# A change to a kernel

A Trainium2 kernel in Tile. Each change is traced through the code before it is run; then its result is given, and at the end why.

## The inputs

From the reference program:

~~~python
D_MODEL = 1024
BATCH = 1
SEQ = 1024
DEPTH = 1
D_MIX = D_MODEL
D_A = D_MIX // 2
D_B = D_MIX - D_A
N_HEADS_A = 4
HEAD_DIM_A = D_A // N_HEADS_A
CHUNK = 128
N_GROUPS_B = 4
GROUP_DIM_B = D_B // N_GROUPS_B
D_IN = 3 * D_A + 2 * D_B
EPS = 1e-6
kernel_name = "hybrid_gmlp_fnet_encoder_layer"
_first_inputs = setup_inputs
_narrow_inputs = setup_inputs
_drawn_inputs = setup_inputs
def setup_inputs(seed: int = 0) -> dict:
    key = jax.random.key(seed)
    ks = jax.random.split(key, 16)
    f32 = jnp.float32
    x = jax.random.normal(ks[0], (BATCH, SEQ, D_MODEL), f32)
    pre_g = 1.0 + 0.02 * jax.random.normal(ks[1], (DEPTH, D_MODEL), f32)
    post_g = 1.0 + 0.02 * jax.random.normal(ks[2], (DEPTH, D_MODEL), f32)
    w_in = jax.random.normal(ks[3], (DEPTH, D_MODEL, D_IN), f32) * D_MODEL ** -0.5
    ln_g = 1.0 + 0.02 * jax.random.normal(ks[4], (DEPTH, D_A), f32)
    ln_b = 0.02 * jax.random.normal(ks[5], (DEPTH, D_A), f32)
    w_s = jax.random.normal(ks[6], (DEPTH, N_HEADS_A, CHUNK, CHUNK), f32) * CHUNK ** -0.5
    b_s = 0.02 * jax.random.normal(ks[7], (DEPTH, N_HEADS_A, CHUNK), f32)
    w_f = jax.random.normal(ks[8], (DEPTH, N_GROUPS_B, GROUP_DIM_B, GROUP_DIM_B), f32) * GROUP_DIM_B ** -0.5
    b_f = 0.02 * jax.random.normal(ks[9], (DEPTH, N_GROUPS_B, GROUP_DIM_B), f32)
    w_out = jax.random.normal(ks[10], (DEPTH, D_MIX, D_MODEL), f32) * D_MIX ** -0.5
    return {"x": x, "pre_g": pre_g, "post_g": post_g, "w_in": w_in,
            "ln_g": ln_g, "ln_b": ln_b, "w_s": w_s, "b_s": b_s,
            "w_f": w_f, "b_f": b_f, "w_out": w_out}
def setup_inputs(seed=0):
    import zlib
    import numpy as np
    out = dict(_first_inputs(seed))
    spreads = {}
    factors = {}
    for name, (base, spread) in spreads.items():
        noise = np.random.default_rng([zlib.crc32(name.encode()), seed]).standard_normal(out[name].shape)
        drawn = base * np.exp(spread * noise) if base else spread * noise
        out[name] = __import__('jax').numpy.asarray(drawn.astype(out[name].dtype))
    for name, factor in factors.items():
        out[name] = (out[name] * factor).astype(out[name].dtype)
    return out
def setup_inputs(seed=0):
    out = dict(_narrow_inputs(seed))
    wider = {'post_g': 4.42, 'ln_g': 7.21, 'ln_b': 6.11, 'b_s': 6.78, 'b_f': 4.28}
    for name, times in wider.items():
        mean = out[name].mean()
        out[name] = (mean + times * (out[name] - mean)).astype(out[name].dtype)
    return out
def setup_inputs(seed=0):
    import zlib
    import numpy as np
    out = dict(_drawn_inputs(seed))
    spreads = {}
    factors = {}
    for name, (base, spread) in spreads.items():
        noise = np.random.default_rng([zlib.crc32(name.encode()), seed]).standard_normal(out[name].shape)
        drawn = base * np.exp(spread * noise) if base else spread * noise
        out[name] = __import__('jax').numpy.asarray(drawn.astype(out[name].dtype))
    for name, factor in factors.items():
        out[name] = (out[name] * factor).astype(out[name].dtype)
    return out
~~~

## The kernel

This version passes the check below.

~~~python
from contextlib import ExitStack
import concourse.bass as bass
import concourse.tile as tile
from concourse import mybir
from concourse.masks import make_identity
from concourse._compat import with_exitstack
F32 = mybir.dt.float32
F32R = mybir.dt.float32r
AF = mybir.ActivationFunctionType
ALU = mybir.AluOpType
PE = mybir.EngineType.PE
P = 128
S = 1024
D = 1024
KT = D // P
EPS = 1e-6
WARM = 8
LOAD_HALF = 1
FOLD_AT = (0, 1, 3, 4, 5, 7, 8, 10)
WZ_AT = (2, 6)
GATE_AT = (2, 4, 6, 8)
Z_AT = (3, 5, 6, 7, 9, 10, 12, 13)
DFT_AT = (14, 15, 16, 17)
FOURIER_AT = (16, 17, 18, 20)
RSQRT2 = 0.7071067811865476
@with_exitstack
def encoder_layer_kernel(
    ctx: ExitStack,
    tc: tile.TileContext,
    x0: bass.AP,
    xT: bass.AP,
    x: bass.AP,
    w_nat: bass.AP,
    w_fea: bass.AP,
    w_out: bass.AP,
    w_sT: bass.AP,
    w_f: bass.AP,
    b_s: bass.AP,
    post_g: bass.AP,
    dft: bass.AP,
    out: bass.AP,
):
    nc = tc.nc
    big = ctx.enter_context(tc.tile_pool(name="big", bufs=1))
    con = ctx.enter_context(tc.tile_pool(name="con", bufs=1))
    sm = ctx.enter_context(tc.tile_pool(name="sm", bufs=4))
    ps = ctx.enter_context(tc.tile_pool(name="ps", bufs=8, space=bass.MemoryType.PSUM))
    NS = 40
    def slot(name, shape=(P, 1024), dt=F32):
        return big.tile(list(shape), dt, tag="S", name=name, bufs=NS)
    tmp = raw_slot = slot
    def quad(name, shape, dt=F32):
        return big.tile(list(shape), dt, tag="Q", name=name, bufs=2)
    def bank(name):
        return ps.tile([P, 512], F32, tag="ps", name=name)
    def split(src, hi, lo, hi_on_act=True):
        if hi_on_act:
            nc.scalar.copy(hi, src)
        else:
            nc.vector.tensor_copy(hi, src)
        nc.vector.tensor_tensor(lo, src, hi.bitcast(F32), op=ALU.subtract)
    def mm3(o, lh, ll, rh, rl, start, stop, **kw):
        nc.tensor.matmul(o, lh, rh, start=start, stop=False, **kw)
        nc.tensor.matmul(o, lh, rl, start=False, stop=False, **kw)
        nc.tensor.matmul(o, ll, rh, start=False, stop=stop, **kw)
    head = slot("head")
    wv0 = raw_slot("wv0")
    head0 = con.tile([P, 276], F32, name="head0")
    vec_sb = head0[:, 0:20]
    nc.sync.dma_start(head0, x0[:, 0:276])
    nc.sync.dma_start(wv0[:, 0:512], w_nat[1, 0])
    nc.sync.dma_start(head[:, 256:1024], x0[:, 276:1044])
    pre_g, ln_g, b_f, ln_b = (vec_sb[:, a:b] for a, b in ((0, 8), (8, 12), (12, 16), (16, 20)))
    ones = con.tile([P, P], F32, name="ones")
    nc.vector.memset(ones, 1.0)
    ones_r = con.tile([P, P], F32R, name="ones_r")
    nc.scalar.copy(ones_r, ones)
    expo = con.tile([P, 8], F32, name="expo")
    nc.gpsimd.memset(expo, -0.5)
    eps = con.tile([P, 1], F32, name="eps")
    nc.gpsimd.memset(eps, EPS)
    ident = con.tile([P, P], F32, name="ident")
    make_identity(nc, ident)
    def rsqrt(dst, src):
        nc.gpsimd.tensor_tensor(dst, src, expo[:, 0:src.shape[1]], op=ALU.pow)
    pe_order = tc.manual_schedule(engines={PE})
    ctx.enter_context(pe_order)
    warm = bank("warm")
    for i in range(WARM):
        nc.tensor.matmul(warm[:, 0:P], ones, ones, start=True, stop=True)
    halves = [slice(0, 512), slice(512, 1024)]
    hh, hl, wv = [], [], []
    sq = tmp("sq")
    xs = {}
    def square(kt):
        if kt == 0:
            nc.scalar.activation(sq[:, 0:256], head0[:, 20:276], AF.Square)
            nc.scalar.activation(sq[:, 256:1024], head[:, 256:1024], AF.Square)
        else:
            sq1 = tmp(f"sq{kt}")
            nc.scalar.activation(sq1, xs[kt], AF.Square)
            nc.vector.tensor_tensor(sq, sq, sq1, op=ALU.add)
    wvh = quad("wvh", (P, 8, 512), F32R)
    for kt in range(KT):
        if kt == 0:
            xr, pg = head, pre_g[:, 0:1]
        else:
            xr = raw_slot(f"xr{kt}")
            nc.sync.dma_start(xr, xT[kt - 1])
            pg = pre_g[:, kt:kt + 1]
        if kt % 2 == 0:
            wr = wv0 if kt == 0 else raw_slot(f"wv{kt}")
            wv.append((wvh[:, kt:kt + 2], slot(f"wvl{kt}", (P, 2, 512), F32R)))
        wrv = wr.rearrange("p (k n) -> p k n", k=2)[:, kt % 2]
        wh, wl = (t[:, kt % 2] for t in wv[-1])
        if kt > 0:
            nc.sync.dma_start(wrv, w_nat[1, kt])
        h = slot(f"hh{kt}", dt=F32R)
        l = slot(f"hl{kt}", dt=F32R)
        hh.append(h)
        hl.append(l)
        if kt == 0:
            split(wrv, wh, wl, hi_on_act=False)
        for sl in ([slice(0, 256), slice(256, 640), slice(640, 1024)] if kt == 0 else [slice(0, 1024)]):
            src = head0[:, 20:276] if kt == 0 and sl.start == 0 else xr[:, sl]
            nc.scalar.activation(h[:, sl], src, AF.Copy, scale=pg)
            nc.vector.scalar_tensor_tensor(l[:, sl], src, pg, h[:, sl].bitcast(F32), op0=ALU.mult, op1=ALU.subtract)
        if kt > 0:
            split(wrv, wh, wl)
        if kt > 0:
            square(kt - 1)
        xs[kt] = xr
    square(KT - 1)
    sqh = tmp("sqh", dt=F32R)
    sql = tmp("sql", dt=F32R)
    split(sq, sqh, sql)
    def chunk(t, c):
        return t[:, c * P:(c + 1) * P]
    def row_sum(o, hi, lo, sl):
        nc.tensor.matmul(o, ones_r, hi[:, sl], start=True, stop=False)
        nc.tensor.matmul(o, ones_r, lo[:, sl], start=False, stop=True)
    rcol = con.tile([P, 8], F32, name="rcol")
    msq = con.tile([P, 8], F32, name="msq")
    R = slot("R")
    Rq = [sm.tile([P, 512], F32, tag="t", name=f"Rq{i}", bufs=4) for i in range(2)]
    def stat_rows(i):
        prow = bank(f"prow{i}")
        row_sum(prow, sqh, sql, halves[i])
        nc.scalar.copy(Rq[i], prow)
    def diagonal(o, t, scale):
        nc.vector.scalar_tensor_tensor(sm.tile([P, P], F32, name="junk", bufs=1), t, scale, ident, op0=ALU.mult, op1=ALU.mult, accum_out=o)
    def stat_finish():
        for i in range(8):
            diagonal(msq[:, i:i + 1], chunk(Rq[i // 4], i % 4), 1.0 / D)
        nc.vector.tensor_scalar_add(msq, msq, EPS)
        rsqrt(rcol, msq)
    def rstd_row():
        for i, sl in enumerate(halves):
            r = R[:, sl]
            nc.scalar.activation(r, Rq[i], AF.Abs_reciprocal_sqrt, bias=eps, scale=1.0 / D)
            t = sm.tile([P, 512], F32, tag="t", name=f"newton{i}", bufs=4)
            nc.vector.tensor_tensor(t, r, r, op=ALU.mult)
            nc.vector.scalar_tensor_tensor(t, Rq[i], D * EPS, t, op0=ALU.add, op1=ALU.mult)
            nc.vector.tensor_scalar(t, t, -0.5 / D, 1.5, op0=ALU.mult, op1=ALU.add)
            nc.vector.tensor_tensor(r, r, t, op=ALU.mult)
    v = quad("v", (P, 8, 512))
    def v_finish(c, pv):
        vt = v[:, c]
        nc.scalar.activation(vt, pv, AF.Gelu, scale=rcol[:, c:c + 1])
        st = sm.tile([P, 6], F32, name="st")
        nc.vector.bn_stats(st, vt)
        mv = sm.tile([P, 2], F32, name="mv")
        nc.vector.bn_aggr(mv, st)
        ve = sm.tile([P, 1], F32, name="ve")
        nc.vector.tensor_scalar_add(ve, mv[:, 1:2], EPS)
        rs = sm.tile([P, 1], F32, name="rs")
        rsqrt(rs, ve)
        nb = sm.tile([P, 1], F32, name="nb")
        nc.vector.scalar_tensor_tensor(nb, mv[:, 0:1], -1.0, rs, op0=ALU.mult, op1=ALU.mult)
        nc.scalar.activation(vt, vt, AF.Identity, scale=rs, bias=nb)
    def v_step(pv, c, kt):
        wh, wl = (t[:, kt % 2] for t in wv[kt // 2])
        mm3(pv, chunk(hh[kt], c), chunk(hl[kt], c), wh, wl, kt == 0, kt == KT - 1)
    wz = []
    acc = con.tile([P, 260], F32, name="acc")
    h512 = con.tile([P, KT], F32, name="h512")
    def wz_load(i):
        wr = raw_slot(f"wz{i}")
        wrv = wr.rearrange("p (k n) -> p k n", k=2)
        nc.sync.dma_start(wrv, w_nat[0, 2 * i:2 * i + 2].rearrange("k p n -> p k n"))
        fw = tmp(f"fw{i}", (P, 2, 512))
        w4 = wrv.rearrange("p k (g c) -> p k g c", g=4)
        e4 = fw[:, :, 0:260].rearrange("p k (g c) -> p k g c", g=4)
        o4 = fw[:, :, 260:512].rearrange("p k (g c) -> p k g c", g=4)
        a, b = w4[:, :, :, 1:64], w4[:, :, :, 127:64:-1]
        nc.vector.tensor_tensor(e4[:, :, :, 1:64], a, b, op=ALU.add)
        nc.vector.tensor_tensor(o4, a, b, op=ALU.subtract)
        nc.vector.tensor_copy(e4[:, :, :, 0:65:64], w4[:, :, :, 0:65:64])
        for k in range(2):
            kt = 2 * i + k
            h5 = h512[:, kt:kt + 1]
            nc.vector.tensor_tensor(h5, hh[kt].bitcast(F32)[:, 512:513], hl[kt].bitcast(F32)[:, 512:513], op=ALU.add)
            if kt == 0:
                nc.vector.tensor_scalar_mul(acc, fw[:, k, 0:260], h5)
            else:
                nc.vector.scalar_tensor_tensor(acc, fw[:, k, 0:260], h5, acc, op0=ALU.mult, op1=ALU.add)
        t = slot(f"wzh{i}", (P, 2, 512), F32R), slot(f"wzl{i}", (P, 2, 512), F32R)
        split(fw, *t)
        wz.append(t)
    wsTb = slot("wsTb", (P, 2, 512))
    ws_sb, Tb = wsTb[:, 0], wsTb[:, 1]
    wfcs = slot("wfcs")
    wf_sb, cs_sb = wfcs[:, 0:512], wfcs[:, 512:641]
    def const_load():
        nc.sync.dma_start(ws_sb, w_sT)
        nc.sync.dma_start(Tb, b_s.broadcast_to([P, 512]))
        nc.sync.dma_start(cs_sb, dft[:, 780:909])
        nc.sync.dma_start(wf_sb, w_f)
    def feature_load(f):
        wr = raw_slot(f"wf{f}r")
        nc.sync.dma_start(wr, w_fea[f])
        wh = slot(f"wf{f}h", dt=F32R)
        wl = slot(f"wf{f}l", dt=F32R)
        split(wr, wh, wl)
        return wh, wl
    pvs = [bank(f"pv{c}") for c in range(7)]
    for cs in (range(2), range(2, 5), range(5, 7)):
        for term in range(3):
            for c in cs:
                nc.tensor.matmul(pvs[c], chunk((hl if term == 2 else hh)[0], c), wv[0][term == 1][:, 0], start=term == 0, stop=False)
    for kt in range(1, KT):
        for c in range(7):
            v_step(pvs[c], c, kt)
            if kt == KT - 1:
                v_finish(c, pvs[c])
            if (kt, c) in ((5, 6), (6, 2)):
                stat_rows(kt - 5)
        if kt == 6:
            stat_finish()
            rstd_row()
            wq = [feature_load(0)]
            wz_load(0)
            const_load()
            wq.append(feature_load(1))
            wz_load(1)
    pv = bank("pv7")
    for kt in range(KT):
        v_step(pv, 7, kt)
    v_finish(7, pv)
    pz = []
    folds = {}
    def z_fold(kt):
        hs = tmp(f"hs{kt}")
        nc.sync.dma_start(hs, xT[kt - 1] if kt else x0[:, 20:1044])
        nc.vector.scalar_tensor_tensor(hs, hs, pre_g[:, kt:kt + 1], R, op0=ALU.mult, op1=ALU.mult)
        sd = tmp(f"sd{kt}", (P, 2, 4, P))
        hv = hs.rearrange("p (b a) -> p a b", a=8)
        for i, op in enumerate((ALU.add, ALU.subtract)):
            nc.vector.tensor_tensor(sd[:, i, 1:4], hv[:, 1:4], hv[:, 7:4:-1, ::-1], op=op)
            nc.vector.tensor_tensor(sd[:, i, 0, 1:P], hs[:, 4:512:4], hs[:, 1020:512:-4], op=op)
            nc.vector.tensor_copy(sd[:, i, 0, 0:1], hs[:, 0:1])
        folds[kt] = tmp(f"fh{kt}", (P, 2, 4, P), F32R), tmp(f"fl{kt}", (P, 2, 4, P), F32R)
        split(sd, *folds[kt])
    def z_step(kt):
        if kt == 0:
            pz.extend(bank(f"pz{t}") for t in range(4))
        fh, fl = folds[kt]
        wh, wl = (t[:, kt % 2] for t in wz[kt // 2])
        for t in range(4):
            for i, cs in enumerate((slice(0, 260), slice(260, 512))):
                for j, (l, r) in enumerate(((fh, wh), (fh, wl), (fl, wh))):
                    nc.tensor.matmul(pz[t][:, cs], l[:, i, t], r[:, cs], start=kt == 0 and i == 0 and j == 0, stop=kt == KT - 1 and i == 1 and j == 2, skip_group_check=True)
    z = []
    def z_evac():
        nc.vector.tensor_scalar_mul(acc, acc, R[:, 512:513])
        zu = slot("zu", (P, 2, 4, P), F32R)
        zr = [slot(f"zr{i}", (P, 2, 4, P)) for i in range(2)]
        z.extend([zu, zr[0][:, 0], zr[0][:, 1], zr[1][:, 0]])
        for t in range(4):
            for cs, c0, c1 in ((slice(0, 260), 0, 65), (slice(260, 512), 65, P)):
                pv = pz[t][:, cs].rearrange("p (g c) -> p g c", g=4)
                if t == 0:
                    split(pv, zu[:, 0, :, c0:c1], zu[:, 1, :, c0:c1])
                else:
                    nc.scalar.copy(z[t][:, :, c0:c1], pv)
    Z = []
    def dft_group(g):
        H = tmp(f"H{g}", (P, 10, 65))
        T = tmp(f"T{g}", (P, 10, 65))
        Zm = tmp(f"Zm{g}", (P, 8, 65))
        pa, pb = bank(f"pa{g}"), bank(f"pb{g}")
        def mm(o, lhsT, c0, c1, first, last):
            nc.tensor.matmul(o, lhsT, dft_sb[:, c0:c1], start=first, stop=last, skip_group_check=True)
        zu = z[0]
        mm3(pa[:, 0:260], zu[:, 0, g], zu[:, 1, g], du[:, 0], du[:, 1], True, False, skip_group_check=True)
        mm(pa[0:65, 0:260].rearrange("p (m r k) -> p m r k", m=2, r=2)[:, :, 0], acc[:, g * 65:g * 65 + 65], 650, 780, False, False)
        mm(pa[:, 260:390], z[2][:, g], 390, 520, False, True)
        mm(pb[:, 0:130], z[1][:, g], 260, 390, True, False)
        mm(pb[:, 130:260], z[3][:, g], 520, 650, False, True)
        nc.scalar.copy(H[:, 0:6], pa[:, 0:390].rearrange("p (a k) -> p a k", a=6))
        nc.scalar.copy(H[:, 6:10], pb[:, 0:260].rearrange("p (a k) -> p a k", a=4))
        def tt(o, a, b, op):
            nc.vector.tensor_tensor(o, a, b, op=op)
        def stt(o, n, c, e):
            nc.vector.scalar_tensor_tensor(o, n, c, e, op0=ALU.mult, op1=ALU.add)
        tt(T[:, 0:2], H[:, 6:8], H[:, 8:10], ALU.add)
        tt(T[:, 2:4], H[:, 6:8], H[:, 8:10], ALU.subtract)
        h, t, q = H[64:P], T[64:P], Zm[64:P]
        tt(t[:, 4:6], h[:, 1:4:2], h[:, 5:3:-1], ALU.add)
        tt(t[:, 6:8], h[:, 1:4:2], h[:, 5:3:-1], ALU.subtract)
        tt(t[:, 8], t[:, 3], t[:, 0], ALU.add)
        tt(t[:, 9], t[:, 3], t[:, 0], ALU.subtract)
        tt(q[:, 0:7:6], t[:, 4:8:2], t[:, 1:3], ALU.add)
        tt(q[:, 4:1:-2], t[:, 4:8:2], t[:, 1:3], ALU.subtract)
        stt(q[:, 7:0:-6], t[:, 8:10], RSQRT2, t[:, 5:8:2])
        stt(q[:, 3:6:2], t[:, 8:10], -RSQRT2, t[:, 5:8:2])
        h, t, q = H[0:65], T[0:65], Zm[0:65]
        tt(t[:, 4:6], h[:, 0:3:2], h[:, 4:6], ALU.add)
        tt(t[:, 6:8], h[:, 0:3:2], h[:, 4:6], ALU.subtract)
        tt(t[:, 8], t[:, 1], t[:, 2], ALU.add)
        tt(t[:, 9], t[:, 1], t[:, 2], ALU.subtract)
        tt(q[:, 0:3:2], t[:, 4:8:2], t[:, 0:4:3], ALU.add)
        tt(q[:, 4:7:2], t[:, 4:8:2], t[:, 0:4:3], ALU.subtract)
        stt(q[:, 1:4:2], t[:, 8:10], RSQRT2, t[:, 5:8:2])
        stt(q[:, 5:8:2], t[:, 8:10], -RSQRT2, t[:, 5:8:2])
        zs = slot(f"Z{g}", (P, 2, 8, 65), F32R)
        split(Zm, zs[:, 0], zs[:, 1])
        Z.append(zs)
    cw = {}
    def channel_split():
        wfs = slot("wfs", (P, 2, 512), F32R)
        css = slot("css", (P, 2, P), F32R)
        split(wf_sb, wfs[:, 0], wfs[:, 1])
        split(cs_sb[:, 0:P], css[:, 0], css[:, 1])
        split(dft_sb[:, 0:260], du[:, 0], du[:, 1])
        cw["w"], cw["c"] = wfs, css
    def channel_dft():
        ch = slot("cwh", (P, 2, 512), F32R)
        cl = slot("cwl", (P, 2, 512), F32R)
        pc = bank("pc")
        mm3(pc, cw["c"][:, 0], cw["c"][:, 1], cw["w"][:, 0], cw["w"][:, 1], True, True)
        split(pc, ch[:, 0], cl[:, 0])
        for t in (ch, cl):
            nc.vector.tensor_scalar_mul(t[:, 1], t[:, 0].bitcast(F32), cs_sb[:, 128:129])
        cw["m"] = ch, cl
    def gate_bias():
        pt = bank("pt")
        row_sum(pt, wss[:, 0], wss[:, 1], slice(0, 512))
        for hd in range(4):
            sl = slice(hd * P, (hd + 1) * P)
            nc.vector.scalar_tensor_tensor(Tb[:, sl], pt[:, sl], ln_b[:, hd:hd + 1], Tb[:, sl], op0=ALU.mult, op1=ALU.add)
    wss = slot("wss", (P, 2, 512), F32R)
    split(ws_sb, wss[:, 0], wss[:, 1])
    def feature_tile(f, epilogue):
        wh, wl = wq[f]
        for half, sl in enumerate(halves):
            pf = bank(f"pf{f}{half}")
            for kt in range(KT):
                ks = slice(kt * P, (kt + 1) * P)
                mm3(pf, wh[:, ks], wl[:, ks], hh[kt][:, sl], hl[kt][:, sl], kt == 0, kt == KT - 1)
            if 2 * f + half in FOURIER_AT:
                fourier_group(FOURIER_AT.index(2 * f + half))
            epilogue(half, sl, pf)
            if half == LOAD_HALF and f + 2 < 12:
                wq.append(feature_load(f + 2))
            after(2 * f + half)
    Bf = []
    def fourier_group(g):
        if g == 0:
            Bf.append(quad("mixB", (P, 4, S)))
        Bg = Bf[0][:, g].rearrange("p (k n) -> p k n", k=8)
        gs = slice(g * P, (g + 1) * P)
        ch, cl = cw["m"]
        for half in range(2):
            ks = slice(half * 4, half * 4 + 4)
            po = [bank(f"po{g}{half}{i}") for i in range(2)]
            for i in range(2):
                mm3(po[i][:, 0:260], ch[:, i, gs], cl[:, i, gs], Z[g][:, 0, ks], Z[g][:, 1, ks], True, True)
            p0, p1 = (p[:, 0:260].rearrange("p (k n) -> p k n", k=4) for p in po)
            nc.scalar.activation(Bg[:, ks, 0:65], p0, AF.Identity, bias=b_f[:, g:g + 1])
            lo = 4 - half * 4
            rev = Bg[:, lo:lo + 4, 127:64:-1][:, ::-1, :]
            nc.vector.tensor_scalar_add(rev, p1[:, :, 1:64], b_f[:, g:g + 1])
    U = quad("mixA", (P, 4, S))
    def gate_head(hd):
        hs = slice(hd * P, (hd + 1) * P)
        tb = Tb[:, hs].unsqueeze(1).broadcast_to([P, 4, P])
        for half, sl in enumerate(halves):
            pg = bank(f"pg{hd}{half}")
            for i in range(4):
                c = half * 4 + i
                nc.tensor.matmul(pg[:, i * P:(i + 1) * P], v[:, c, hs], ws_sb[:, hs], start=i == 0, stop=i == 3, skip_group_check=True)
            t = sm.tile([P, 512], F32, tag="t", name="gate", bufs=4)
            nc.vector.scalar_tensor_tensor(t.rearrange("p (c n) -> p c n", c=4), pg.rearrange("p (c n) -> p c n", c=4), ln_g[:, hd:hd + 1], tb, op0=ALU.mult, op1=ALU.add)
            nc.vector.tensor_tensor(U[:, hd, sl], U[:, hd, sl], t, op=ALU.mult)
    def u_epilogue(f):
        def run(half, sl, pf):
            t = sm.tile([P, 512], F32, tag="t", name="t", bufs=4)
            nc.vector.tensor_tensor(t, pf, R[:, sl], op=ALU.mult)
            nc.scalar.activation(U[:, f, sl], t, AF.Gelu)
        return run
    def g_epilogue(src):
        def run(half, sl, pf):
            t = sm.tile([P, 512], F32, tag="t", name="t", bufs=4)
            nc.vector.tensor_tensor(t, pf, R[:, sl], op=ALU.mult)
            nc.scalar.activation(t, t, AF.Silu)
            m = src()[:, sl]
            nc.vector.tensor_tensor(m, t, m, op=ALU.mult)
        return run
    gate_at = GATE_AT
    z_at = Z_AT
    dft_sb = slot("dft_sb", (P, 780))
    du = slot("du", (P, 2, 260), F32R)
    def after(i):
        if i == gate_at[0]:
            gate_bias()
        for kt in range(KT):
            if FOLD_AT[kt] == i:
                z_fold(kt)
        for j in range(2):
            if WZ_AT[j] == i:
                wz_load(2 + j)
        if i in gate_at:
            gate_head(gate_at.index(i))
        if i in z_at:
            kt = z_at.index(i)
            z_step(kt)
        if i == 9:
            nc.sync.dma_start(dft_sb, dft[:, 0:780])
            channel_split()
        if i == z_at[-1]:
            channel_dft()
            z_evac()
        if i in DFT_AT:
            dft_group(DFT_AT.index(i))
    for f in range(4):
        feature_tile(f, u_epilogue(f))
    for f in range(4, 8):
        feature_tile(f, g_epilogue(lambda f=f: U[:, f - 4]))
    W = {}
    def quarter(q, i):
        r, c = {"11": (0, 0), "12": (0, 1), "21": (1, 0), "22": (1, 1)}[q]
        k = 4 * r + 2 * i
        return w_out[k:k + 2, :, c * 512:(c + 1) * 512].rearrange("k p n -> p k n")
    def w_split(key, i, src):
        h = slot(f"wo{key}{i}h", (P, 2, 512), F32R)
        l = slot(f"wo{key}{i}l", (P, 2, 512), F32R)
        split(src, h, l)
        W[key, i] = h, l
    raw = {}
    def w_high(key):
        for i in range(2):
            W[key, i] = slot(f"wo{key}{i}h", (P, 2, 512), F32R), slot(f"wo{key}{i}l", (P, 2, 512), F32R)
            nc.scalar.copy(W[key, i][0], raw[key, i])
    def w_low(key, i):
        h, l = W[key, i]
        nc.vector.tensor_tensor(l, raw[key, i], h.bitcast(F32), op=ALU.subtract)
    def w_raw(key, i):
        raw[key, i] = slot(f"wo{key}{i}", (P, 2, 512))
        nc.sync.dma_start(raw[key, i], quarter(key, i))
    def w_load(key, i):
        w_raw(key, i)
        w_split(key, i, raw[key, i])
    def w_sum(key, i, base, add):
        t = raw.pop((base, i))
        if (add, i) in raw:
            nc.vector.tensor_tensor(t, t, raw[add, i], op=ALU.add)
        else:
            nc.gpsimd.dma_start(t, quarter(add, i), accum_op=ALU.add)
        raw[key, i] = t
    mixB = lambda: Bf[0]
    def block(m, c):
        return m[:, :, c * P:(c + 1) * P]
    def comb_tile(name):
        return slot(name, (P, 2, 4, P), F32R)
    def plain_ops(c):
        out = []
        for n, m in (("a", U), ("b", mixB())):
            t = comb_tile(f"pl{n}{c}")
            split(block(m, c), t[:, 0], t[:, 1])
            out.append(t)
        return out
    sums_of = {}
    def operand(g, key):
        A11, A12, A21, A22 = (block(m, 2 * g + j) for j in range(2) for m in (U, mixB()))
        first = {"q1": A11, "p2": A12, "q4": A22}
        parts = {"q5": ("s1", A21, A22), "q6": ("s2", A11, "s1"), "q7": ("s3", A21, A11), "q3": ("s4", A12, "s2")}
        t = comb_tile(f"c{key}{g}")
        if key in parts:
            n, l, r = parts[key]
            src = sums_of[g, n] = sm.tile([P, 4, P], F32, tag="t", name=n, bufs=4)
            nc.vector.tensor_tensor(src, l, sums_of[g, r] if isinstance(r, str) else r, op=ALU.subtract)
        else:
            src = first[key]
        if key == "q4":
            nc.scalar.activation(t[:, 0], src, AF.Copy, scale=-1.0)
            yield t
            nc.vector.scalar_tensor_tensor(t[:, 1], src, -1.0, t[:, 0].bitcast(F32), op0=ALU.mult, op1=ALU.subtract)
        else:
            nc.scalar.copy(t[:, 0], src)
            yield t
            nc.vector.tensor_tensor(t[:, 1], src, t[:, 0].bitcast(F32), op=ALU.subtract)
        yield
    FULL = ("q1", "q5", "q6", "p2", "q7", "q3", "q4")
    ORDER = [(g, k) for g in range(1, 4) for k in FULL]
    WITH = {"q1": "11", "q5": "T1", "q6": "T2", "p2": "21", "q7": "T3", "q3": "22", "q4": "T4"}
    def product(o, t, key, start, stop, lo=0, hi=512):
        for e in range(4):
            wh, wl = (w[:, e % 2, lo:hi] for w in W[key, e // 2])
            mm3(o, t[:, 0, e], t[:, 1, e], wh, wl, start and e == 0, stop and e == 3, skip_group_check=True)
    for f in range(8, 12):
        feature_tile(f, g_epilogue(lambda f=f: Bf[0][:, f - 8]))
        if f < 10:
            for key in ("11", "21"):
                w_load(key, f - 8)
                del raw[key, f - 8]
        elif f == 10:
            for key in ("12", "22"):
                for i in range(2):
                    w_raw(key, i)
            for i in range(2):
                w_split("12", i, raw["12", i])
    x_t = x.rearrange("(c p) d -> c p d", c=8)
    out_t = out.rearrange("(c p) d -> c p d", c=8)
    xin, yt, ssq, part = {}, {}, {}, {}
    pg_sb = slot("pg_sb")
    DIRECT = 1, 6, 7
    def x_load(c):
        if c not in DIRECT:
            return
        xin[c] = slot(f"x{c}")
        nc.sync.dma_start(xin[c], x_t[c])
    due = []
    ready = {}
    def y_part(c, n, src, lo, hi, outs=()):
        w = hi - lo
        j = len(ready.setdefault(c, []))
        ready[c].append((src, lo, hi))
        if j == 0:
            ssq[c] = sm.tile([P, 4], F32, name="ssq")
            part[c] = sm.tile([P, 1], F32, name="part")
        jk = sm.tile([P, 512], F32, tag="t", name="jk", bufs=4)
        nc.scalar.activation(jk[:, 0:w], src, AF.Square, accum_out=ssq[c][:, j:j + 1])
        nc.vector.tensor_scalar_add(part[c], ssq[c][:, j:j + 1], D * EPS if j == 0 else part[c])
        if j == n - 1:
            rs = sm.tile([P, 1], F32, name="rsy")
            rsqrt(rs, part[c])
            part[c] = rs
        if c in DIRECT:
            nc.vector.tensor_tensor(yt[c][:, lo:hi], src, pg_sb[:, lo:hi], op=ALU.mult)
        if j == n - 1:
            if outs:
                y_out(c, outs)
            else:
                due.append(c)
    def y_out(c, outs):
        if c not in DIRECT:
            for src, lo, hi in ready[c]:
                nc.vector.scalar_tensor_tensor(yt[c][:, lo:hi], src, part[c], pg_sb[:, lo:hi], op0=ALU.mult, op1=ALU.mult)
            nc.gpsimd.dma_start(yt[c], x_t[c], accum_op=ALU.add)
        for lo, hi in outs:
            if c in DIRECT:
                nc.vector.scalar_tensor_tensor(yt[c][:, lo:hi], yt[c][:, lo:hi], part[c], xin[c][:, lo:hi], op0=ALU.mult, op1=ALU.add)
            nc.sync.dma_start(out_t[c][:, lo:hi], yt[c][:, lo:hi])
    cuts = (0, 256), (256, 512)
    pl = [plain_ops(c) for c in range(2)]
    for i in range(2):
        w_split("22", i, raw["22", i])
    for i in range(2):
        w_raw("11", i)
    nc.sync.dma_start(pg_sb, post_g.broadcast_to([P, D]))
    nc.vector.tensor_scalar_mul(pg_sb, pg_sb, float(D) ** 0.5)
    sums = (("T1", "11", "12"), ("T2", "T1", "22"), ("T3", "12", "22"), ("T4", "T2", "21"))
    ops = {}
    def stream():
        old = None
        for g, key in ORDER:
            o = operand(g, key)
            if old:
                next(old)
            ops[g, key] = next(o)
            old = o
            yield
        next(old)
        pl[1] = plain_ops(1)
        yield
    def y_due(cs):
        for c in list(cs):
            if c in due:
                due.remove(c)
                y_out(c, [(0, D)])
    ahead = stream()
    def make_sum(j):
        for i in range(2):
            w_sum(sums[j][0], i, *sums[j][1:])
    def split_sum(j):
        for i in range(2):
            w_split(sums[j][0], i, raw[sums[j][0], i])
    ctx.enter_context(tc.manual_schedule(engines={mybir.EngineType.DVE}))
    pys = {}
    for k, (c, n) in enumerate(((0, 0), (0, 1), (1, 1))):
        if n == 0:
            yt[c] = slot(f"y{c}")
        py = pys[c, n] = bank(f"py{c}{n}")
        product(py, pl[c][0], "1" + str(n + 1), True, False)
        product(py, pl[c][1], "2" + str(n + 1), False, True)
        next(ahead)
        if k < 2:
            make_sum(k)
            split_sum(k)
        if k == 1:
            for i in range(2):
                raw.pop(("22", i))
            make_sum(2)
            make_sum(3)
        if c == 0:
            y_part(c, 2, py, n * 512, n * 512 + 512)
    lo, hi = slice(0, 512), slice(512, 1024)
    at = {}
    w_high("T3")
    LATE = {"q1": (2, 0), "q5": (2, 1), "q6": (3, 0), "p2": (3, 1)}
    for g, key in ORDER:
        a, b = 2 * g, 2 * g + 1
        op = ops.pop((g, key))
        before = due[:]
        if key == "q1":
            at[g] = [bank(f"b{n}{g}") for n in "abc"]
            yt[a], yt[b] = slot(f"y{a}"), slot(f"y{b}")
        ba, bb, bc = at[g]
        done = None
        if key == "q1":
            product(ba, op, "11", True, False)
            nc.scalar.copy(yt[b][:, lo], ba)
        elif key == "q5":
            product(bc, op, "T1", True, False)
            nc.vector.tensor_tensor(yt[b][:, hi], bc, yt[b][:, lo], op=ALU.subtract)
        elif key == "q6":
            product(bb, op, "T2", True, False)
            nc.vector.tensor_tensor(yt[a][:, hi], bb, yt[b][:, lo], op=ALU.subtract)
            x_load(b)
        elif key == "p2":
            product(ba, op, "21", False, True)
            done = a, ba, 0, 512
        elif key == "q7":
            product(bb, op, "T3", False, False)
            nc.vector.tensor_tensor(yt[b][:, hi], bb, yt[b][:, hi], op=ALU.add)
            done = b, yt[b][:, hi], 512, 1024
            x_load(a)
        elif key == "q3":
            product(bc, op, "22", False, True)
            nc.vector.tensor_tensor(yt[a][:, hi], bc, yt[a][:, hi], op=ALU.add)
            done = a, yt[a][:, hi], 512, 1024
        else:
            product(bb, op, "T4", False, True)
            nc.vector.tensor_tensor(yt[b][:, lo], yt[b][:, lo], bb, op=ALU.subtract)
            done = b, yt[b][:, lo], 0, 512
        next(ahead, None)
        if done:
            y_part(done[0], 2, *done[1:])
        if g > 1 or key in FULL[4:]:
            y_due(before)
        if g == 1 and key in LATE:
            j, i = LATE[key]
            w_low(sums[j][0], i)
            if key == "q5":
                w_high("T4")
        if (g, key) == (3, "q7"):
            x_load(1)
            yt[1] = slot("y1")
            y_part(1, 3, pys[1, 1], 512, 1024)
    y_due(due)
    for l, h in cuts:
        py = bank(f"py1{l}")[:, 0:256]
        product(py, pl[1][0], "11", True, False, l, h)
        product(py, pl[1][1], "21", False, True, l, h)
        y_part(1, 3, py, l, h, [(512, 1024), (0, 512)])
def _dft_consts():
    import numpy as np
    r, k2, c = np.arange(128), np.arange(65), np.arange(128)
    def cis(s):
        a = 2 * np.pi * ((s[:, None] * k2[None, :]) % 1024) / 1024
        return np.stack([np.cos(a), -np.sin(a)], axis=1)
    u = cis(4 * r)
    sign = np.where(r % 2 == 0, 1.0, -1.0)[:, None, None]
    m = [u, sign * u, cis(1 + 8 * r), cis(2 + 8 * r), cis(3 + 8 * r)]
    alt = np.broadcast_to(np.where(k2 % 2 == 0, 1.0, -1.0), (128, 2, 65))
    b = 2 * np.pi * ((c[:, None] * np.where(r <= 64, r, r - 64)[None, :]) % 128) / 128
    n = 1.0 / np.sqrt(1024.0 * 128.0)
    cs = n * np.where(r <= 64, np.cos(b), np.sin(b))
    parts = [t.reshape(128, 130) for t in m + [alt]] + [cs, np.where(r <= 64, 1.0, -1.0)[:, None]]
    return np.concatenate(parts, axis=1).astype(np.float32)
def kernel(**inputs):
    import numpy as np
    import concourse.bacc as _bacc
    from concourse.bass_utils import run_bass_kernel_spmd as _run
    a = {k: np.asarray(v) for k, v in inputs.items()}
    x = a["x"][0]
    w = a["w_in"][0]
    u, v, ga, z, gb = (w[:, i * 512:(i + 1) * 512] for i in range(5))
    fea = np.concatenate([u, ga, gb], axis=1).reshape(8, 128, 12, 128).transpose(2, 1, 0, 3).reshape(12, 128, 1024)
    arrays = {
        "x0": np.concatenate([a["pre_g"].reshape(8, 128).T, a["ln_g"].reshape(4, 128).T, a["b_f"].reshape(4, 128).T, a["ln_b"].reshape(4, 128).T, x.T[0:128]], axis=1),
        "xT": x.T[128:].reshape(7, 128, 1024),
        "x": x,
        "w_nat": np.stack([z.reshape(8, 128, 512), v.reshape(8, 128, 512)]),
        "w_fea": fea,
        "w_out": a["w_out"][0].reshape(8, 128, 1024),
        "w_sT": a["w_s"][0].transpose(2, 0, 1).reshape(128, 512),
        "w_f": a["w_f"][0].transpose(1, 0, 2).reshape(128, 512),
        "b_s": a["b_s"].reshape(1, 512),
        "post_g": a["post_g"].reshape(1, 1024),
        "dft": _dft_consts(),
    }
    arrays = {f"in_{k}": np.ascontiguousarray(v) for k, v in arrays.items()}
    nc = _bacc.Bacc("TRN2", target_bir_lowering=False, num_devices=1)
    args = {k[3:]: nc.dram_tensor(k, v.shape, mybir.dt.from_np(v.dtype), kind="ExternalInput").ap() for k, v in arrays.items()}
    args["out"] = nc.dram_tensor("out_0", (S, D), F32, kind="ExternalOutput").ap()
    with tile.TileContext(nc) as tc:
        encoder_layer_kernel(tc, **args)
    r = _run(nc, [arrays], core_ids=[0])
    return r.results[0]["out_0"].reshape(1, S, D)
~~~

## The check

Each version is built for the chip and then run in the instruction-level simulator with its race detector on. The run must end, and the outputs must be finite and agree with the reference within bounds. A version can fail by a data race, a semaphore race, a deadlock, NaN or inf, wrong values, a read of memory that it has not written, or a refusal by the build. The simulator fills memory that was never written with NaN and refuses most reads of bytes that still belong to an earlier tile. Tile gives a tile its slot at its first write; tiles of one tag take their slots in the order in which the code first writes them, while other ready work may be reordered; a deadlock over slots is found when the kernel is built.

## Change 1, to the kernel above

~~~diff
--- before.py
+++ after.py
@@ -473,13 +473,6 @@
         return m[:, :, c * P:(c + 1) * P]
     def comb_tile(name):
         return slot(name, (P, 2, 4, P), F32R)
-    def plain_ops(c):
-        out = []
-        for n, m in (("a", U), ("b", mixB())):
-            t = comb_tile(f"pl{n}{c}")
-            split(block(m, c), t[:, 0], t[:, 1])
-            out.append(t)
-        return out
     sums_of = {}
     def operand(g, key):
         A11, A12, A21, A22 = (block(m, 2 * g + j) for j in range(2) for m in (U, mixB()))
@@ -501,13 +494,29 @@
             yield t
             nc.vector.tensor_tensor(t[:, 1], src, t[:, 0].bitcast(F32), op=ALU.subtract)
         yield
-    FULL = ("q1", "q5", "q6", "p2", "q7", "q3", "q4")
-    ORDER = [(g, k) for g in range(1, 4) for k in FULL]
+    ORDER = [(g, k) for k in ("q1", "p2", "q3", "q5", "q6", "q7", "q4") for g in (0, 1)]
+    ORDER += [(2, "q1"), (3, "q1"), (2, "q5"), (3, "q5"), (2, "q6"), (3, "q6"), (2, "p2"), (2, "q7"), (3, "q7"), (2, "q4"), (3, "q4")]
+    ORDER += [(2, "q3"), (3, "q3"), (3, "p2")]
+    GEN = ORDER[:4] + [(g, k) for g in (0, 1) for k in ("q5", "q6", "q3")] + ORDER[10:]
+    CALLS = (2, 2, 2, 2, 0, 0, 1, 0, 1)
     WITH = {"q1": "11", "q5": "T1", "q6": "T2", "p2": "21", "q7": "T3", "q3": "22", "q4": "T4"}
     def product(o, t, key, start, stop, lo=0, hi=512):
         for e in range(4):
             wh, wl = (w[:, e % 2, lo:hi] for w in W[key, e // 2])
             mm3(o, t[:, 0, e], t[:, 1, e], wh, wl, start and e == 0, stop and e == 3, skip_group_check=True)
+    ops = {}
+    def stream():
+        old = None
+        for g, key in GEN:
+            o = operand(g, key)
+            if old:
+                next(old)
+            ops[g, key] = next(o)
+            old = o
+            yield
+        next(old)
+        yield
+    ahead = stream()
     for f in range(8, 12):
         feature_tile(f, g_epilogue(lambda f=f: Bf[0][:, f - 8]))
         if f < 10:
@@ -515,16 +524,19 @@
                 w_load(key, f - 8)
                 del raw[key, f - 8]
         elif f == 10:
-            for key in ("12", "22"):
+            for i in range(2):
+                w_load("22", i)
+            for key in ("11", "12"):
                 for i in range(2):
                     w_raw(key, i)
-            for i in range(2):
-                w_split("12", i, raw["12", i])
+        if f > 9:
+            next(ahead)
+    next(ahead)
     x_t = x.rearrange("(c p) d -> c p d", c=8)
     out_t = out.rearrange("(c p) d -> c p d", c=8)
     xin, yt, ssq, part = {}, {}, {}, {}
     pg_sb = slot("pg_sb")
-    DIRECT = 1, 6, 7
+    DIRECT = 4, 6, 7
     def x_load(c):
         if c not in DIRECT:
             return
@@ -562,118 +574,89 @@
             if c in DIRECT:
                 nc.vector.scalar_tensor_tensor(yt[c][:, lo:hi], yt[c][:, lo:hi], part[c], xin[c][:, lo:hi], op0=ALU.mult, op1=ALU.add)
             nc.sync.dma_start(out_t[c][:, lo:hi], yt[c][:, lo:hi])
-    cuts = (0, 256), (256, 512)
-    pl = [plain_ops(c) for c in range(2)]
-    for i in range(2):
-        w_split("22", i, raw["22", i])
-    for i in range(2):
-        w_raw("11", i)
     nc.sync.dma_start(pg_sb, post_g.broadcast_to([P, D]))
     nc.vector.tensor_scalar_mul(pg_sb, pg_sb, float(D) ** 0.5)
-    sums = (("T1", "11", "12"), ("T2", "T1", "22"), ("T3", "12", "22"), ("T4", "T2", "21"))
-    ops = {}
-    def stream():
-        old = None
-        for g, key in ORDER:
-            o = operand(g, key)
-            if old:
-                next(old)
-            ops[g, key] = next(o)
-            old = o
-            yield
-        next(old)
-        pl[1] = plain_ops(1)
-        yield
     def y_due(cs):
         for c in list(cs):
             if c in due:
                 due.remove(c)
                 y_out(c, [(0, D)])
-    ahead = stream()
-    def make_sum(j):
-        for i in range(2):
-            w_sum(sums[j][0], i, *sums[j][1:])
-    def split_sum(j):
-        for i in range(2):
-            w_split(sums[j][0], i, raw[sums[j][0], i])
+    lo, hi = slice(0, 512), slice(512, 1024)
+    cuts = (0, 256), (256, 512)
+    at = {}
     ctx.enter_context(tc.manual_schedule(engines={mybir.EngineType.DVE}))
-    pys = {}
-    for k, (c, n) in enumerate(((0, 0), (0, 1), (1, 1))):
-        if n == 0:
-            yt[c] = slot(f"y{c}")
-        py = pys[c, n] = bank(f"py{c}{n}")
-        product(py, pl[c][0], "1" + str(n + 1), True, False)
-        product(py, pl[c][1], "2" + str(n + 1), False, True)
-        next(ahead)
-        if k < 2:
-            make_sum(k)
-            split_sum(k)
-        if k == 1:
-            for i in range(2):
-                raw.pop(("22", i))
-            make_sum(2)
-            make_sum(3)
-        if c == 0:
-            y_part(c, 2, py, n * 512, n * 512 + 512)
-    lo, hi = slice(0, 512), slice(512, 1024)
-    at = {}
-    w_high("T3")
-    LATE = {"q1": (2, 0), "q5": (2, 1), "q6": (3, 0), "p2": (3, 1)}
-    for g, key in ORDER:
+    for n, (g, key) in enumerate(ORDER):
         a, b = 2 * g, 2 * g + 1
         op = ops.pop((g, key))
         before = due[:]
         if key == "q1":
-            at[g] = [bank(f"b{n}{g}") for n in "abc"]
+            at[g] = [bank(f"b{m}{g}") for m in ("abcd" if g == 3 else "abc")]
             yt[a], yt[b] = slot(f"y{a}"), slot(f"y{b}")
-        ba, bb, bc = at[g]
-        done = None
-        if key == "q1":
+        ba, bb, bc = at[g][:3]
+        halves3 = list(zip((ba, at[g][-1]), cuts))
+        done = []
+        if key == "q1" and g == 3:
+            for t, (l, h) in halves3:
+                product(t[:, 0:256], op, "11", True, False, l, h)
+                nc.scalar.copy(yt[b][:, l:h], t[:, 0:256])
+        elif key == "q1":
             product(ba, op, "11", True, False)
             nc.scalar.copy(yt[b][:, lo], ba)
+        elif key == "q3":
+            product(bc, op, "22", g < 2, g > 1)
+            if g < 2:
+                nc.vector.tensor_tensor(yt[b][:, hi], bc, yt[b][:, lo], op=ALU.add)
         elif key == "q5":
-            product(bc, op, "T1", True, False)
-            nc.vector.tensor_tensor(yt[b][:, hi], bc, yt[b][:, lo], op=ALU.subtract)
+            product(bc, op, "T1", g > 1, g < 2)
+            nc.vector.tensor_tensor(yt[b][:, hi], bc, yt[b][:, hi if g < 2 else lo], op=ALU.subtract)
         elif key == "q6":
             product(bb, op, "T2", True, False)
             nc.vector.tensor_tensor(yt[a][:, hi], bb, yt[b][:, lo], op=ALU.subtract)
             x_load(b)
-        elif key == "p2":
+        elif key == "p2" and g < 3:
             product(ba, op, "21", False, True)
-            done = a, ba, 0, 512
+            done.append((a, 2, ba, 0, 512))
         elif key == "q7":
             product(bb, op, "T3", False, False)
             nc.vector.tensor_tensor(yt[b][:, hi], bb, yt[b][:, hi], op=ALU.add)
-            done = b, yt[b][:, hi], 512, 1024
+            done.append((b, 2, yt[b][:, hi], 512, 1024))
             x_load(a)
-        elif key == "q3":
-            product(bc, op, "22", False, True)
-            nc.vector.tensor_tensor(yt[a][:, hi], bc, yt[a][:, hi], op=ALU.add)
-            done = a, yt[a][:, hi], 512, 1024
-        else:
+        elif key == "q4":
             product(bb, op, "T4", False, True)
             nc.vector.tensor_tensor(yt[b][:, lo], yt[b][:, lo], bb, op=ALU.subtract)
-            done = b, yt[b][:, lo], 0, 512
-        next(ahead, None)
-        if done:
-            y_part(done[0], 2, *done[1:])
-        if g > 1 or key in FULL[4:]:
-            y_due(before)
-        if g == 1 and key in LATE:
-            j, i = LATE[key]
-            w_low(sums[j][0], i)
-            if key == "q5":
+            done.append((b, 2, yt[b][:, lo], 0, 512))
+        if key == ("q6" if g < 2 else "q3"):
+            nc.vector.tensor_tensor(yt[a][:, hi], bc, yt[a][:, hi], op=ALU.add)
+            done.append((a, 3 if g == 3 else 2, yt[a][:, hi], 512, 1024))
+        for _ in range(CALLS[n] if n < len(CALLS) else 1):
+            next(ahead, None)
+        if n == 1:
+            for i in range(2):
+                w_sum("T1", i, "11", "12")
+                w_split("T1", i, raw["T1", i])
+        elif n == 3:
+            for i in range(2):
+                w_sum("T2", i, "T1", "22")
+                del raw["22", i]
+                w_sum("T3", i, "12", "22")
+            for i in range(2):
+                w_split("T2", i, raw["T2", i])
+                w_sum("T4", i, "T2", "21")
+        elif n == 5:
+            w_high("T3")
+        elif n in (6, 7):
+            w_low("T3", n - 6)
+            if n == 7:
                 w_high("T4")
-        if (g, key) == (3, "q7"):
-            x_load(1)
-            yt[1] = slot("y1")
-            y_part(1, 3, pys[1, 1], 512, 1024)
-    y_due(due)
-    for l, h in cuts:
-        py = bank(f"py1{l}")[:, 0:256]
-        product(py, pl[1][0], "11", True, False, l, h)
-        product(py, pl[1][1], "21", False, True, l, h)
-        y_part(1, 3, py, l, h, [(512, 1024), (0, 512)])
+        elif n in (8, 9):
+            w_low("T4", n - 8)
+        if key == "p2" and g == 3:
+            for t, (l, h) in halves3:
+                product(t[:, 0:256], op, "21", False, True, l, h)
+                y_part(a, 3, t[:, 0:256], l, h, [(512, 1024), (0, 512)])
+        for d in done:
+            y_part(*d)
+        y_due(before)
 def _dft_consts():
     import numpy as np
     r, k2, c = np.arange(128), np.arange(65), np.arange(128)
~~~

### Trace

1. The diff, hunk by hunk.
 - `plain_ops` goes: blocks 0 and 1 lose their direct product.
 - `ORDER` becomes 28 entries over g = 0..3. `GEN`, `CALLS`, `ops` and `stream` move ahead of the f = 8..11 loop.
 - At f == 10: `w_load("22", i)`, then raw "11" and "12" (tag S). `next(ahead)` runs after f = 10, after f = 11 and once more.
 - `DIRECT` becomes 4, 6, 7.
 - The main loop covers all g. For g < 2, q3 precedes q5 in bank bc. For g == 3, ba plus a fourth bank hold 256 columns each. Weight sums are made at n = 1, 3 and 5..9.

2. Does every `ops.pop((g, key))` find its operand? `GEN` is q1_0, q1_1, p2_0, p2_1, then q5, q6, q3 for g 0 and for g 1, then `ORDER[10:]`: 28 items. Three exist at loop entry. `CALLS` 2,2,2,2 gives 11 by the end of n = 3 (last q7_0). Steps 4 and 5 add none, n = 6 adds q7_1, n = 8 q4_0, n = 9 q4_1: 14. After that each step adds one, n + 5 in total. The low half is emitted by `next(old)` one call later: q3_1's low at n = 3, when q7_0 is made, for use at n = 5; q7_0's at n = 6 for use at n = 10; the last, p2_3, at n = 24 for use at n = 27. Every low write is in the code before its product.

3. Are sources complete when read? After f = 10 the item is q1_0, which reads only `U`, finished at f = 7. After f = 11 it is q1_1, also `U`. The first reader of mixB, p2_0, follows the loop, so all four `Bf[0]` rows are written. For differences, q5 sets s1, q6 sets s2 from s1, q3 sets s4 from s2, and `GEN` keeps that order for each g. No key is missing.

4. Does the reordered algebra hold? For g < 2: bc = q3, `yt[b]` hi = q3 + q1. Then bc = q3 + q5 and hi = bc − hi = q5 − q1. At q6, `yt[a]` hi = q6 − q1, then plus bc gives q6 − q1 + q5 + q3. At q7, hi of b becomes q6 + q7 + q5 − q1. At q4, lo of b is q1 − (q6 + q7 + q4). These are the old formulas. For g ≥ 2, q5 starts bc and q3 closes it; `yt[a]` hi receives the sum at q3. Moving q4 before q3 is harmless, since q3 reads only bc and `yt[a]` hi.

5. PSUM flags. bc for g < 2: start at q3, none at q5; a read between is synchronised through Tile, and the Trainium skill (PSUM) allows a synchronised read in the middle of a group. For g == 3, `product(t[:, 0:256], ..., True, False, l, h)` starts in two different banks, ba and bd, so neither start clears the other's bits. p2 accumulates later over the same 256 columns. No DVE instruction has two PSUM tensors: every partner is in `yt` or `pg_sb`.

6. Are eight banks enough? First writes: a0, a1, c0, c1, b0, b1, then a2 (n = 14), a3 and d3 (15), c2, c3, b2, b3. a0 is held for `ready[0]` until `y_out(0)` at n = 9, a1 until n = 10, c0 and c1 until n = 8 and 9, b0 and b1 until n = 12 and 13. At n = 14 none of the first six is needed. The tail needs 7. It closes.

7. Weights before use. "11" and "21" are split at f = 8, 9; "22" at f = 10. T1 is split at n = 1 and used at 6; T2 at n = 3, used at 8. T3 high at 5, low at 6 and 7, used at 10. T4 high at 7, low at 8 and 9, used at 12. In n = 3, does `del raw["22", i]` before T3 break the sum? No: `w_sum` then takes the accumulate DMA from `quarter("22", i)`. T4 updates the T2 tile in place after `w_split("T2")` has read it. "12" is never a product, so lacking W["12"] is harmless.

8. Tag S, 40 slots. After f = 10: hh/hl 16, wq[11] 2, R 1, W11/21 8, "22" 6, raw 11/12 4, q1_0 1: 38. q1_1 and p2_0 bring 40 at most, and pg_sb waits only for f = 11's releases. In the loop the tight place is n = 7 to 9. At n = 9: W 12 + T1 4 + T2 4 + T3 4 + T4 three = 27, raw T4 1, pg_sb 1, y0..y3 4, combs q7_0, q7_1, q4_0, q4_1 and q6_1 5: 38. At n = 7, with T3's two raws still held and both T4 parts counted whole: 39 or less. At n = 21, T1 and T2 are released: 20 + 1 + 4 y + 3 x + 5 combs = 33. Each wait is on earlier instructions only.

9. Tag t, 4 buffers, with DVE now in code order. s1_2 comes at n = 12, s1_3 at 13, s2_2 at 14, s2_3 at 15; s2_2 and s2_3 live until s4 at 21 and 22. At 14: s1_2, s1_3, s2_2 and one slot for `jk`. At 18: s2_2, s2_3, s3_3, with s3_2's low emitted just before. `jk` is released when its own ACTIVATE ends. No cycle appears.

10. Output bookkeeping. Rows 0..5 and 7 get two parts each. Row 6 gets hi at q3, then two quarters at p2, n = 3, and the last calls `y_out`. xin[7] is loaded at q6, xin[4] and xin[6] at q7, all before use. Rows 0 and 2 write `yt` lo from a0/a1 in `y_out`. Row 4 becomes due at n = 25 and leaves at n = 26; row 7 leaves at 25; nothing is stranded. `part` peaks at three of four buffers.

11. Do removed names linger? `FULL`, `sums`, `pl`, `pys` and `make_sum` have no remaining use. The bank comprehension uses `m`, the main loop `n`.

12. Forecast. No step leads to a failure. The riskiest new access is bc for g < 2, read after q3 and accumulated by q5; `hi if g < 2 else lo` makes the subtraction right. Slot pressure on tag S peaks at its limit around f = 11, where releases come from PE work already issued. A pass is expected.

Verdict before the run: it passes the check (chance of passing: 87 in 100).

### Result

The version passed the check.

## Why change 1 passed

A near version read memory that it had not written, or went out of bounds:

~~~text
RuntimeError: Attempt to read data for sbuf tensor cq31_2170 (id: 307) accessed memory that's potentially conflicting with
  - hh6_178 (line 50, id: 45)
~~~

From that version to this one:

~~~diff
--- before.py
+++ after.py
@@ -499,5 +499,5 @@
     ORDER += [(2, "q3"), (3, "q3"), (3, "p2")]
     GEN = ORDER[:4] + [(g, k) for g in (0, 1) for k in ("q5", "q6", "q3")] + ORDER[10:]
-    CALLS = (2, 2, 2, 1, 0, 1, 0, 1, 1)
+    CALLS = (2, 2, 2, 2, 0, 0, 1, 0, 1)
     WITH = {"q1": "11", "q5": "T1", "q6": "T2", "p2": "21", "q7": "T3", "q3": "22", "q4": "T4"}
     def product(o, t, key, start, stop, lo=0, hi=512):
~~~

The easiest place to break was the pacing of the `stream` generator. `operand` writes a comb tile in two goes: `nc.scalar.copy(t[:, 0], src)` before `yield t`, and `t[:, 1]` only when `next(old)` resumes it, on the following call of the stream. `product` reads both halves, `t[:, 0, e]` and `t[:, 1, e]`. So one more `next(ahead)` than the one that makes the operand itself must run before its product.

Three items exist at loop entry. With `CALLS = (2, 2, 2, 2, 0, 0, 1, 0, 1)` the count is 11 after n = 3. The tenth is q3 of g = 1; the eleventh, q7 of g = 0, triggers the low half of the tenth. Its product comes at n = 5, so the write precedes the read.

The near version's `(2, 2, 2, 1, 0, 1, 0, 1, 1)` stops at 10 after n = 3 and adds nothing at n = 4. At n = 5 the product stands before the `next(ahead, None)` loop, so the low half had no writer yet. The message names `cq31`, the comb of q3, g = 1: its tag S slot had held `hh6`, whose bytes still lay in the unwritten half. The deciding order comes from the code; the message and the check's stated rules confirm it. On a chip the near version would likely multiply stale `hh6` values; not run.

The trace in hindsight. The forecast was right. Step 2 decided it: "q3_1's low at n = 3, when q7_0 is made, for use at n = 5" is exactly what the near version lacks, although step 12 named bank bc as the riskiest access.

Step 1, "Weight sums are made at n = 1, 3 and 5..9": `w_sum` is called only at n = 1 and 3; n = 5 to 9 only split T3 and T4 through `w_high` and `w_low`.

Step 2, "After that each step adds one, n + 5 in total": the total reaches 28 at n = 23; n = 24 only emits the last low half, and later steps add nothing.

Step 8, "20 + 1 + 4 y + 3 x + 5 combs = 33" at n = 21: x7 is loaded at n = 19, x4 at n = 21 and x6 at n = 22, so there are two x tiles; W "11" is last used by q1_3 at n = 15, so it is released too and the weights are 16, not 20; the sum is 28.

The pass settles that the build found no deadlock over tags S, t and the PSUM banks.

To carry over. When a generator writes the second half of an operand only on the following call, and a change repaces those calls, count calls before each product and require one call beyond the one that made the operand being used.
